# A change to a kernel

A Trainium2 kernel in raw Bass. Each change is traced through the code before it is run; then its result is given, and at the end why.

## The inputs

From the reference program:

~~~python
D_MODEL = 1024
BATCH = 1
SEQ = 256
DEPTH = 2
CHUNK = 64
Q_BLOCK = 128
N_A_LAYERS = DEPTH // 2
N_B_LAYERS = DEPTH - N_A_LAYERS
RWKV_HEAD = 64
RWKV_HEADS = D_MODEL // RWKV_HEAD
DECAY_LORA = 64
ICLR_LORA = 64
GATE_LORA = 160
LNX_EPS = 64e-5
MLA_HEADS = 16
QK_NOPE = 64
QK_ROPE = 32
V_HEAD = 64
Q_LORA = 384
KV_LORA = 256
ROPE_THETA = 10000.0
NEG_INF = -1e30
D_FF = 2816
CONV_W = 3
NORM_EPS = 1e-6
ROPE_THETA_2 = 500000.0
ROPE_FRACTION = 4
N_MIXERS = 2
DIFF_HEAD_DIM = 64
DIFF_HEADS = D_MODEL // (2 * DIFF_HEAD_DIM)
DIFF_V_DIM = 2 * DIFF_HEAD_DIM
DSA_HEAD_DIM = 64
DSA_HEADS = D_MODEL // DSA_HEAD_DIM
DSA_Q_RANK = D_MODEL // 4
IDX_HEADS = 8
IDX_DIM = 64
TOPK_MAX = 256
D_FF_2 = 4 * D_MODEL
N_DIFF_LAYERS = (DEPTH + 1) // 2
N_DSA_LAYERS = DEPTH // 2
_drawn_inputs = setup_inputs
def setup_inputs(seed=0):
    out = dict(first_inputs(seed))
    for name, value in second_inputs(seed + 1).items():
        if name != "x":
            out[name + "_2"] = value
    return out
def setup_inputs(seed=0):
    import zlib
    import numpy as np
    out = dict(_drawn_inputs(seed))
    spreads = {}
    factors = {'ffn_conv_b': 4.873,
     'a_w1': 6.473,
     'a_w2': 6.807,
     'norm_mix_2': 4.338,
     'norm_mlp_2': 3.507,
     'diff_q_norm_2': 8.0,
     'diff_k_norm_2': 8.0,
     'diff_lam_q1_2': 4.913,
     'diff_lam_k1_2': 8.0,
     'diff_subln_2': 5.899,
     'dsa_cq_norm_2': 7.153,
     'dsa_q_norm_2': 8.0,
     'dsa_k_norm_2': 8.0}
    for name, (base, spread) in spreads.items():
        noise = np.random.default_rng([zlib.crc32(name.encode()), seed]).standard_normal(out[name].shape)
        drawn = base * np.exp(spread * noise) if base else spread * noise
        out[name] = __import__('jax').numpy.asarray(drawn.astype(out[name].dtype))
    for name, factor in factors.items():
        out[name] = (out[name] * factor).astype(out[name].dtype)
    return out
~~~

## The kernel

This version passes the check below. Parts that the changes do not touch are left out, as marked.

~~~python
from contextlib import ExitStack
import math
import numpy as np
import concourse.bass as bass
from concourse import mybir
F32 = mybir.dt.float32
F32R = mybir.dt.float32r
I32 = mybir.dt.int32
ALU = mybir.AluOpType
ACT = mybir.ActivationFunctionType
AX_X = mybir.AxisListType.X
P = 128
# ... lines 13 to 15 left out
KT = D // P
# ... lines 17 to 37 left out
E05 = math.exp(-0.5)
LAM_INIT = 0.8 - 0.6 * math.exp(-0.3 * 0)
COLS = [("g0_mix", 8), ("g0_ffn", 8), ("g1_mix", 8), ("g_kv", 8), ("g1_ffn", 8), ("n0_mix", 8),
        ("n0_mlp", 8), ("n1_mix", 8), ("n1_mlp", 8), ("mu", 48), ("w0", 8), ("a0", 8), ("k_k", 8),
# ... lines 42 to 45 left out
CONSTS = [("ident", 128), ("eps", 2), ("blk16", 64), ("sel", 142), ("unit16", 16), ("amask", 384),
# ... lines 47 to 50 left out
CH = 64
NCK = T // CH
def offsets(table):
    at, out = 0, {}
# ... lines 55 to 58 left out
def program(nc, d, out_d):
    COL, NCOL = offsets(COLS)
    ROW, NROW = offsets(ROWS)
    CON, NCON = offsets(CONSTS)
    ctx = ExitStack()
    with ctx:
# ... lines 65 to 70 left out
        def over(name, base, at, shape, dt=F32R):
# ... lines 72 to 74 left out
        ps = ctx.enter_context(nc.psum_tensor("ps", [P, 8, 512], F32))
# ... lines 76 to 83 left out
        rows = sb("rows", [P, NROW])
        con = sb("con", [P, NCON])
# ... lines 86 to 105 left out
        def row(name):
            a, n = ROW[name]
            return rows[:, a:a + n]
        def cst(name):
            a, n = CON[name]
            return con[:, a:a + n]
        ident = cst("ident")
# ... lines 113 to 155 left out
        job_rdy = sem("job_rdy")
# ... lines 157 to 160 left out
        x_done = sem("x_done")
        f1_rdy = sem("f1_rdy")
        gc_rdy = sem("gc_rdy")
        ge_rdy = sem("ge_rdy")
        h_rdy = sem("h_rdy")
        hs_rdy = sem("hs_rdy")
        gate_rdy = sem("gate_rdy")
        half_rdy = sem("half_rdy")
        lo_rdy = sem("lo_rdy")
        xs_rdy = sem("xs_rdy")
        wk = {n: sem("wk_" + n) for n in
# ... lines 172 to 178 stand in the diff
               "k2d", "nab", "clean",
               "nsn", "neven", "nblk",
               "nrep", "nev", "nsol", "ex",
               "bt", "btc",
               "mm", "cpv", "cpa",
               "mean", "cen", "sqr", "rstd", "yn",
               "g", "gx", "cv"]}
        pool_c = sem("pool_c")
        qz_rdy = sem("qz_rdy")
        rs_rdy = sem("rs_rdy")
        uq_in = sem("uq_in")
# ... lines 190 to 262 left out
        JOBS = [("k", 4), ("lora", 2), ("wz", 4), ("r", 4), ("v", 2), ("bonus", 1),
                ("v2", 2), ("bk", 4), ("kvu", 8), ("qu", 8),
                ("qt1", 4), ("din", 8), ("din2", 4), ("sin", 4), ("uqx", 2),
                ("uqq", 4), ("sin2", 6), ("k3", 4)]
        J, NJ = offsets(JOBS)
# ... lines 268 to 270 left out
        def bank(j):
            return 4 + j % 4
# ... lines 273 to 289 left out
        def jobs_use(name, per_slot):
            def put(a0, n, j0):
                for s in range(n):
                    a_last[a0 + s] = (job_rdy, j0 + per_slot * (s + 1))
# ... lines 294 to 296 left out
        jobs_use("w_v", 2)(a_at["w_v"] + 1, 1, J["v2"][0])
# ... lines 298 to 303 left out
        for w, n in [("wo0", 2), ("ffn0", 11), ("wo1", 2), ("ffn1", 11), ("din", 6), ("wo2", 2),
                     ("mlp0", 8), ("sin", 5), ("wo3", 2), ("mlp1", 8)]:
            for c in range(n):
# ... lines 307 to 313 left out
                if w in ("din", "sin"):
                    a_free.append((job_rdy, in_job(w, c) + 2))
# ... lines 316 to 326 left out
        def a_half(w, slot, half):
            if w.startswith("ffn"):
                return ringA[:, slot, :].rearrange("p (k j n) -> p k j n", k=KT, j=2)[
                    :, :, :, half * P:(half + 1) * P]
            return ringA[:, slot, :].rearrange("p (k n) -> p k n", k=KT)[
# ... lines 332 to 345 left out
        AR = ARf.rearrange("p (k c j t) -> p k c j t", k=KT, c=NCK, j=2)
        ARg = ARf.rearrange("p (g j t) -> p g j t", g=KT * NCK, j=2)
# ... lines 348 to 350 left out
        bon = c(32)
# ... lines 352 to 355 left out
        lm = dl[:, T:T + KT * NCK]
# ... lines 357 to 361 left out
        kwl = [over("kwl0", "arena", 6144, [P, 2048]), over("kwl1", "rows", 1024, [P, 2048])]
# ... lines 363 to 365 left out
        def k_unit(s):
            if s < 2:
                return by_k(ringA[:, 1, 2048 * s:2048 * s + 2048])
            return by_k(vtok if s == 2 else rows[:, 3072:5120])
        vxh, vxl = over("vxh", "xn", 0, [P, KT, T]), over("vxl", "ringB", 0, [P, KT, T])
        vwh = [over("vwh%d" % i, base, at, [P, 2048])
               for i, (base, at) in enumerate((("arena", 12288), ("rows", 1024),
                                               ("ringB", 4096), ("ringB", 6144)))]
        def v_half(ap, i):
            return ap[:, (a_at["w_v"] + i // 2) % 2, 2048 * (i % 2):2048 * (i % 2) + 2048]
        btk = R[2].rearrange("p (j c) -> p j c", j=2)
        eN = kT_
        hflat = hT[:, :, :].rearrange("p k t -> p (k t)")
# ... lines 379 to 385 stand in the diff
        nprod, nprod1 = rows[:, 3072:3312], rows[:, 3312:3552]
        COLUMNS = [[15, 14, 3], [13, 12, 7], [11, 10, 9, 2], [8, 6, 5, 4, 1]]
        REP = {}
        for b_, widths in enumerate(COLUMNS):
            o_ = 512 * b_
            for w_ in widths:
                REP[BLK - 1 - w_] = (b_, o_, w_)
                o_ += H * w_
        Sst = [xn[:, 1, 512 * i:512 * i + 512] for i in range(2)]
        k2 = xx
        bT = aT
        ytok = hflat
# ... lines 398 to 412 left out
        def head_rows(i):
            return slice(CH * i, CH * i + CH)
# ... lines 415 to 423 left out
        c.at = 6528
# ... lines 425 to 435 left out
        c.at = 20480
# ... lines 437 to 439 left out
        m_v = rows[:, ROW["lnx_w"][0]:ROW["lnx_w"][0] + 2048].rearrange("p (t n) -> p t n", t=2)
# ... lines 441 to 460 left out
        c.at = 18432
# ... lines 462 to 467 left out
        KT8 = rows[:, 0:2048].rearrange("p (k t) -> p k t", k=8)
# ... lines 469 to 484 left out
        c.at = 16384
# ... lines 486 to 491 left out
        s_sq = rows[:, 2048:6144]
        s_uq = rows[:, 0:3072].rearrange("p (k n) -> p k n", k=2)
        s_uqh, s_uql = over("s_uqh", "rows", 3072, [P, 2, 1536]), over("s_uql", "rows", 0, [P, 2, 1536])
# ... lines 495 to 503 left out
        def fm(ap):
            return ap.rearrange("p (k t) -> p k t", k=KT)
# ... lines 506 to 516 left out
        for c_ in range(NCK):
            u_, more = 2 * c_, c_ < NCK - 1
# ... lines 519 to 545 left out
        def _(sp):
            xd = d["x"].rearrange("(t p) n -> p t n", p=P)
            sp.dma_start(x[:, 0, :], xd[:, 0, :]).then_inc(x_in, 16)
            sp.dma_start(con[:, 0:EARLY], d["con"][:, 0:EARLY]).then_inc(early_in, 16)
# ... lines 550 to 552 left out
            sp.dma_start(con[:, EARLY:], d["con"][:, EARLY:]).then_inc(con_in, 16)
# ... lines 554 to 560 left out
            def ffn_loads(w, gate_up):
                n = INST.index(w)
                a0, g0 = a_at[w], G0[w]
                def load_a(ch, par=None):
                    par = ch if par is None else par
                    ap = (a0 + par) % 2
                    if isinstance(ch, int):
                        s, v = a_last[a0 + ch - 2]
# ... lines 569 to 615 left out
            for dst, src in [(g2a_sb, d["a_g2"][0:P, :]),
                             *[(g2b_sb[32 * c:32 * c + 32, :], d["a_g2"][P:GLORA, :])
                               for c in range(NCK)]]:
                sp.dma_start(dst, src).then_inc(late_in, 16)
            sp.wait_ge(kp["wl"], 4)
            for dst, src in [(spread, d["spread"]),
                             *[(rows[head_rows(i), 4 * D:],
# ... lines 623 to 630 left out
            sp.wait_ge(wk["ex"], NCK)
            sp.dma_start(rows[:, 0:4 * D], d["rows"].to_broadcast([P, 4 * D])
# ... lines 633 to 655 left out
        def _(pe):
# ... lines 657 to 659 left out
            def turn_heads(name, half):
# ... lines 661 to 666 left out
                for t in range(NT):
                    for k in range(4 * half, 4 * half + 4):
                        o = (k % 2) * T + t * P
                        last = nc.tensor.transpose(ps[:, tbank(name, k // 2), o:o + P],
                                                   xn[:, t, k * P:(k + 1) * P], ident)
                        if t == 1 and k % 2:
                            last.then_inc(tp_rdy, 1)
            def turn16(name):
                for t in range(NT):
                    if name in XN:
                        pe.wait_ge(xn_rdy, 2 * XN[name] + t + 1)
                    for k in range(KT):
                        o = (k % 2) * T + t * P
                        dst = ps[:, tbank(name, k // 2), o:o + P]
                        if name in LATE:
# ... lines 682 to 685 left out
                            last = nc.tensor.transpose(dst, x[:, t, k * P:(k + 1) * P], ident)
# ... lines 687 to 692 left out
                        else:
                            last = nc.tensor.transpose(dst, xn[:, t, k * P:(k + 1) * P], ident)
                        if t == 1 and k % 2:
                            last.then_inc(tp_rdy, 1)
            def turn_tokens():
                rdy = 2 * XN["o0"]
                for c in range(NCK):
                    pe.wait_ge(*((wk["gx"], 1), (xn_rdy, rdy + 1), (wk["gx"], 2), (xn_rdy, rdy + 2))[c])
                    for p in range(KT):
                        o = (p % 2) * T + c * CH
                        for i in range(2):
                            r = head_rows(i)
                            last = mm(ps[r, tbank("o0", p // 2), o:o + CH],
                                      xnflat[r, c * 512 + p * CH:c * 512 + p * CH + CH],
                                      ident[r, CH * i:CH * i + CH], start=True, stop=True)
                        if c == NCK - 1 and p % 2:
                            last.then_inc(tp_rdy, 1)
            def warm(n):
                for _ in range(n):
                    mm(ps[:, 7, 0:P], ident, ident, start=True, stop=True)
            def keep(n, b):
                for _ in range(n):
                    mm(ps[:, b, 0:T], ident, con[:, 0:T], start=True, stop=True)
# ... lines 716 to 718 left out
            def job_bank(j):
                if j >= 4:
                    pe.wait_ge(job_out, j - 3)
                return bank(j)
            def token_jobs(a, j0, src, kts, chunks):
# ... lines 724 to 726 left out
                for n in chunks:
                    for t in range(NT):
                        b = job_bank(j)
# ... lines 730 to 733 left out
                        last.then_inc(job_rdy, 1)
# ... lines 735 to 795 left out
            def split_jobs(a, j0, name=None, between=None, inside=None):
                banks = (0, 1) if name else (job_bank(j0), job_bank(j0 + 1))
                split_slot(a, banks, name, job_rdy, between, inside)
# ... lines 799 to 904 left out
                chunk_walk(pe, w, step)
                if nf == 2:
                    second(NCH[w] - 1, 1, last_one=True)
            def feature_job(a0, j0, s, xi):
                a, j = a0 + s // 2, j0 + s
                if s % 2 == 0:
                    wait_a(a)
                b = job_bank(j)
                for q in range(2):
                    for k in range(KT):
                        o = k * 512 + (2 * (s % 2) + q) * P
# ... lines 916 to 929 stand in the diff
                        pe.wait_ge(vp["xl" if n else "xh"], 1)
                    for k in range(KT):
                        i = 2 * slot + k // 4
# ... lines 933 to 947 stand in the diff
                pe.wait_ge(wk["azo"], 1)
                for k in range(KT):
                    a0 = CON["sel"][0] + 14 - 2 * k
                    for j in range(4):
                        o = k * T + j * CH
                        last = mm(ps[32 * j:32 * j + 32, 0, 0:CH], con[:, a0:a0 + 32],
                                  xnflat[:, o:o + CH], start=(k == 0), stop=(k == KT - 1))
                last.then_inc(wk["ksum"], 1)
            def key_factors():
                pe.wait_ge(late_in, 16 * 8)
                pe.wait_ge(wk["kinv"], 1)
                pe.wait_ge(wk["azo"], 4)
                for k in range(KT):
                    for j in range(4):
                        r = slice(32 * j, 32 * j + 32)
                        last = mm(ps[:, j, k * CH:k * CH + CH], spread[r, k * P:(k + 1) * P],
                                  kinv[r, :], start=True, stop=True)
                last.then_inc(wk["kall"], 1)
            def block_products(half):
# ... lines 967 to 969 left out
                for c in (2 * half, 2 * half + 1):
                    for k in range(KT):
                        for i in range(2):
                            r = head_rows(i)
                            last = mm(ps[r, c, k * CH:k * CH + CH],
                                      fm(bT)[r, k, c * CH:c * CH + CH], AR[r, k, c, 0, :],
# ... lines 976 to 990 left out
            def token_turn(b, src, c):
                for p in range(KT):
                    for i in range(2):
                        r = head_rows(i)
                        last = mm(ps[r, b, p * CH:p * CH + CH], fm(src)[r, p, c * CH:c * CH + CH],
                                  ident[r, CH * i:CH * i + CH], start=True, stop=True)
# ... lines 997 to 1002 left out
            def key_part(s, q, part):
# ... lines 1004 to 1007 left out
                b = job_bank(J["k"][0] + s)
# ... lines 1009 to 1021 left out
            last.then_inc(job_rdy, 1)
            for s in range(1, 4):
# ... lines 1024 to 1026 left out
                last.then_inc(job_rdy, 1)
# ... lines 1028 to 1031 left out
            b = job_bank(j)
            for k in range(KT):
                for i in range(2):
# ... lines 1035 to 1037 left out
                    last = mm(ps[i * LORA:(i + 1) * LORA, b, 0:T], ringA[:, a % 2, o:o + LORA],
                              fm(MIXES[i][1])[:, k, :], start=(k == 0), stop=(k == KT - 1))
            last.then_inc(job_rdy, 1)
            b = job_bank(j + 1)
            xi = fm(MIXES[2][1])
# ... lines 1043 to 1048 left out
            for k in range(KT):
                o = k * wl + 2 * LORA + P
                for c in range(NCK):
                    last = mm(ps[32 * c:32 * c + 32, b, T:T + CH], ringA[:, a % 2, o:o + 32],
                              xi[:, k, c * CH:c * CH + CH], start=(k == 0), stop=(k == KT - 1))
            last.then_inc(job_rdy, 1)
            pe.wait_ge(const_in, 16 * 4)
            pe.wait_ge(job_out, J["lora"][0] + 1)
            for s in range(4):
                b = job_bank(J["wz"][0] + s)
                for q in range(2):
                    k = 2 * s + q
                    for i, (wsb, b2, done) in enumerate(((w2_sb, b, job_rdy), (a2_sb, s, wk["az"]))):
                        last = mm(ps[:, b2, q * T:(q + 1) * T], wsb[:, k * P:(k + 1) * P],
                                  lT[i * LORA:(i + 1) * LORA, 0:T], start=True, stop=True)
                        if q:
                            last.then_inc(done, 1)
            pe.wait_ge(xs_rdy, 10)
            for s in range(4):
                feature_job(a_at["w_r"], J["r"][0], s, fm(MIXES[4][1]))
                if s == 0:
                    key_sums()
                if s == 1:
                    key_factors()
            for half in range(2):
# ... lines 1074 to 1081 stand in the diff
            pe.wait_ge(wk["ops"], 1)
            for src in (bT, k2):
                for c in range(2):
                    token_turn(job_bank(j), src, c).then_inc(job_rdy, 1)
                    j += 1
            pe.wait_ge(wk["nev"], 8)
            for m, src in enumerate((bT, k2)):
                token_turn(2 + m, src, 2).then_inc(wk["bt"], 1)
            def need(u, name):
                pe.wait_ge(*EV_N[u, name])
            def gate_part(c, i, left, right, first):
                return mm(ps[head_rows(i), c, :], left,
# ... lines 1094 to 1099 left out
            def gates_narrow(cs):
                for i in range(2):
                    for c in cs:
                        r = slice(32 * c, 32 * c + 32)
# ... lines 1104 to 1106 left out
            for u, name in ORDER:
# ... lines 1108 to 1139 left out
                for q in range(4):
                    p = 4 * l + q
                    fq = slice(q * CH, q * CH + CH)
                    fp = slice(p * CH, p * CH + CH)
                    j0 = slice(2 * q * CH, 2 * q * CH + CH)
                    j1 = slice(2 * q * CH + CH, 2 * q * CH + 2 * CH)
                    v = chunk(vtok, c)[:, fp]
                    toks = slice(c * CH, c * CH + CH)
                    if name == "nb":
                        for i in range(2):
                            r = head_rows(i)
                            last = mm(ps[r, b, j0], fm(bT)[r, p, toks], AR[r, p, c, 1, :],
                                      start=True, stop=True)
                        for i in range(2):
                            r = head_rows(i)
                            last = mm(ps[r, b, j1], AR[r, p, c, 0, :], fm(bT)[r, p, toks],
                                      start=True, stop=True)
                    elif name == "sk":
                        for i in range(2):
                            r = head_rows(i)
                            last = mm(ps[r, b, 2 * q * CH:2 * q * CH + 2 * CH], fm(k2)[r, p, toks],
                                      AR[r, p, c, :, :].rearrange("p j t -> p (j t)"),
                                      start=True, stop=True)
                    elif name in ("MT", "y0", "h1", "h2", "h3"):
# ... lines 1164 to 1168 left out
                        for i in range(2):
                            r = head_rows(i)
                            last = mm(ps[r, b, fq], left[r], right[r], start=True, stop=True)
                    elif name == "rhs":
                        if c:
                            for i in range(2):
                                r = head_rows(i)
                                mm(ps[r, b, fq], AR[r, p, c, 0, :], S[r, fp], start=True, stop=False)
                        for i in range(2):
                            r = head_rows(i)
                            last = mm(ps[r, b, fq], AK[r, j0], v[r], start=(c == 0), stop=True)
                    elif name == "S":
                        for i in range(2):
                            r = head_rows(i)
                            mm(ps[r, b, fq], btk_at(1, c)[r, fp], v[r], start=True, stop=False)
                        for i in range(2):
                            r = head_rows(i)
                            last = mm(ps[r, b, fq], btk_at(0, c)[r, fp], L["u1"][r, fq],
                                      start=False, stop=True)
                    else:
                        if c:
                            for i in range(2):
                                r = head_rows(i)
                                mm(ps[r, b, fq], AR[r, p, c, 1, :], S[r, fp], start=True, stop=False)
                        for i in range(2):
                            r = head_rows(i)
                            mm(ps[r, b, fq], AK[r, j1], v[r], start=(c == 0), stop=False)
                        for i in range(2):
                            r = head_rows(i)
# ... lines 1198 to 1213 left out
            def small_turn(b0, src, kts, n):
                pe.wait_ge(pre["tsm"], n)
                for k in range(kts):
                    for t in range(NT):
                        o = (k % 2) * T + t * P
                        last = nc.tensor.transpose(ps[:, b0 + k // 2, o:o + P],
                                                   src[:, t, k * P:(k + 1) * P], ident)
# ... lines 1221 to 1243 left out
            def up(j0, w, cols_, hi, lo, wh, wl, n):
                for left, right, rdy in ((hi, wh, None), (lo, wh, dn["tl"]), (hi, wl, dn["lo"])):
                    if rdy is not None:
                        pe.wait_ge(rdy, n[0] if rdy is dn["tl"] else n[1])
                    for j in range(4):
                        if rdy is None:
                            job_bank(j0 + j)
                        t, o = j % 2, cols_[j // 2]
                        for k in range(len(wh)):
                            last = mm(ps[:, bank(j0 + j), 0:w], left[:, k, t * P:(t + 1) * P],
# ... lines 1254 to 1256 left out
                        if right is wl:
                            last.then_inc(job_rdy, 1)
            def heads_turn(s0, n, src, h0):
                for s in range(s0, s0 + n):
                    if 4 <= s < 10:
                        pe.wait_ge(dn["kto"], s - 3)
                    for i in range(4):
                        h, t = h0 + 2 * (s - s0) + i // 2, i % 2
                        last = nc.tensor.transpose(ps[0:QD, turn_at(s), i * P:(i + 1) * P],
                                                   src[:, t, h, :], ident)
                    last.then_inc(dn["kt"], 1)
            def turn_blocks(j0, blocks):
                for jj in range((len(blocks) + 1) // 2):
                    b = job_bank(j0 + jj)
                    for i in range(2 * jj, min(2 * jj + 2, len(blocks))):
                        src, w = blocks[i]
                        for t in range(NT):
                            o = (i % 2) * T + t * P
                            last = nc.tensor.transpose(ps[0:w, b, o:o + P], src(t), ident)
                    last.then_inc(job_rdy, 1)
            def attend(layer, qt, kt, v, dv, softs, values=None, behind_first=None,
# ... lines 1278 to 1290 left out
                def turn(h):
# ... lines 1292 to 1300 left out
                    for i in range(3):
                        last = nc.tensor.transpose(ps[:, b, i * P:(i + 1) * P],
                                                   pr[:, (per * h) % 4, i * P:(i + 1) * P], ident)
# ... lines 1304 to 1378 left out
            def last_job(b):
                return max(j for j in range(J["din2"][0] + 2) if bank(j) == b)
            def turn_pairs(j, banks):
                for i, b in enumerate(banks):
                    for k in (2 * i, 2 * i + 1):
                        for t in range(NT):
                            o = (k % 2) * T + t * P
                            last = nc.tensor.transpose(ps[:, b, o:o + P],
                                                       d_p[:, j, t, k * P:(k + 1) * P], ident)
                    last.then_inc(pre["dt"], 1)
            def value_part(half, left, right, first=False, last=None):
                a = a_at["din"] + 5
                for t in range(NT):
                    if first and t == 1:
                        pe.wait_ge(job_out, last_job(V5[1]) + 1)
                    for k in range(4 * half, 4 * half + 4):
                        o = (k % 4) * 512
                        ins = mm(ps[:, V5[t], :], left[:, k, t * P:(t + 1) * P],
                                 right[:, half, o:o + 512], start=(first and k == 0),
                                 stop=(last is job_rdy and k == KT - 1))
                    if last is job_rdy:
                        ins.then_inc(job_rdy, 1)
                if last is a_used:
                    ins.then_inc(a_used, 1)
            def values(part):
# ... lines 1404 to 1409 left out
                else:
                    pe.wait_ge(al_rdy, n + 1)
                    value_part(1, hTh, Al, last=job_rdy)
# ... lines 1413 to 1438 left out
            def turn_aside(b0, blocks):
                for i, src in enumerate(blocks):
                    for t in range(NT):
                        o = (i % 2) * T + t * P
                        last = nc.tensor.transpose(ps[:, b0 + i // 2, o:o + P], src(t), ident)
# ... lines 1444 to 1475 left out
            for j, off in ((J["uqx"][0], 1024), (J["uqq"][0], 0), (J["uqq"][0] + 2, 512)):
                for t in range(NT):
                    b = job_bank(j + t)
# ... lines 1479 to 1486 left out
                    last.then_inc(job_rdy, 1)
# ... lines 1488 to 1490 left out
            keep(2, job_bank(J["k3"][0]))
# ... lines 1492 to 1503 left out
        def _(act):
# ... lines 1505 to 1510 left out
            eps = con[:, CON["eps"][0]:CON["eps"][0] + 1]
            eps_l = con[:, CON["eps"][0] + 1:CON["eps"][0] + 2]
# ... lines 1513 to 1546 left out
            def turned(name, gain, gain2=None):
                n = TI[name]
                for k in range(4, 8):
# ... lines 1550 to 1555 left out
                    else:
                        nc.scalar.copy(hT[:, k, :], src).then_inc(ha_rdy, 1)
# ... lines 1558 to 1584 left out
            def res_norm(mi):
# ... lines 1586 to 1589 left out
                def summed(t, half):
                    o = slice(512 * half, 512 * half + 512)
# ... lines 1592 to 1603 left out
            def job(j, *copies, b=None):
                act.wait_ge(job_rdy, j + 1)
                for f in copies:
                    last = f(ps[:, bank(j) if b is None else b, :])
                last.then_inc(job_out, 1)
            def turned_split(name, gain=None, pairs_=range(4)):
                n = TI[name]
                for b in pairs_:
                    act.wait_ge(tp_rdy, 4 * n + b + 1)
                    if gain is None:
                        last = nc.scalar.copy(hTh[:, 2 * b:2 * b + 2, :].rearrange("p k t -> p (k t)"),
# ... lines 1615 to 1619 left out
            def round_slot(a, half):
# ... lines 1621 to 1624 left out
                nc.scalar.copy(k_half(Ah[:, half, :], a, 0), k_half(ringA[:, a % 2, :], a, half)
                               ).then_inc(ah_rdy, 1)
            def round_a(w, ch, par, half):
                a0, g0 = a_at[w], G0[w]
                ap = (a0 + par) % 2
                act.wait_ge(a_loaded[ap], ch * 16 + (32 * ((a0 + par) // 2 + 1) - 16 * par))
                if not isinstance(ch, int) or ch >= 1:
                    act.wait_ge(f1_rdy, ch * 2 + (2 * g0 + half - 1))
                nc.scalar.copy(a_split(w, Ah, half), a_half(w, ap, half)).then_inc(ah_rdy, 1)
            def round_b(w, ch, par, half):
# ... lines 1635 to 1639 left out
                nc.scalar.copy(Bh[:, half, 0:n], ringB[:, bp, half * n:(half + 1) * n]
# ... lines 1641 to 1644 left out
            def ffn(w, gelu, then=None, norm_name=None):
# ... lines 1646 to 1648 left out
                def step(ch, par):
                    last = isinstance(ch, int) and ch == NCH[w] - 1
                    for half in range(2):
# ... lines 1652 to 1656 left out
                        if not gelu or not (start or end):
# ... lines 1658 to 1661 left out
                            nc.scalar.copy(gup if gelu else hsum, ps[:, b:b + 2, c0:c0 + T]
# ... lines 1663 to 1677 left out
                    if then == "sin" and isinstance(ch, int) and ch == NCH[w] - 2:
                        act.wait_ge(uq_in, 16)
                        for k in range(2):
                            nc.scalar.copy(s_uqh[:, k, :], s_uq[:, k, :]).then_inc(uq["hi"], 1)
# ... lines 1682 to 1696 left out
            def turned_keys(j):
                for s in range(4):
                    job(j + s, lambda p: nc.scalar.copy(
                        KT8[:, 2 * s:2 * s + 2, :].rearrange("p k t -> p (k t)"), p))
            def feature_copies(j, dst, parts):
                for s in parts:
                    o = dst[:, 512 * s:512 * s + 512]
                    job(j + s, lambda p, o=o: nc.scalar.copy(o, p))
            def v_copies(j, half):
                for t in range(NT):
                    o = vtok[:, t * D + half * 512:t * D + half * 512 + 512]
                    job(j + t, lambda p, o=o: nc.scalar.copy(o, p))
            def k_round(s):
                act.wait_ge(k_in[s], 16)
                if s >= 2:
                    act.wait_ge(job_rdy, J["k"][0] + s - 1)
                nc.scalar.copy(by_k(kwh[:, s % 2, :]), k_unit(s)).then_inc(kp["wh"], 1)
# ... lines 1714 to 1718 left out
            for half in range(2):
                k_round(half)
                o = slice(4 * half, 4 * half + 4)
                act.wait_ge(xs_rdy, half + 1)
                nc.scalar.copy(kxh[:, o, :], fm(MIXES[3][1])[:, o, :]).then_inc(kp["xh"], 1)
# ... lines 1724 to 1730 left out
            job(j, lambda p: A_(lT[0:LORA, 0:T], p[0:LORA, 0:T], ACT.Tanh),
                lambda p: nc.scalar.copy(lT[LORA:2 * LORA, 0:T], p[LORA:2 * LORA, 0:T]))
            job(j + 1, lambda p: A_(sigg[:, 0:T], p[:, 0:T], ACT.Sigmoid),
                lambda p: A_(sigg[:, T:T + CH], p[:, T:T + CH], ACT.Sigmoid))
            j = J["wz"][0]
            for s in range(4):
                job(j + s, *[lambda p, q=q: A_(fm(zs)[:, 2 * s + q, :], p[:, q * T:(q + 1) * T],
                                               ACT.Sigmoid, bias=col("w0", 2 * s + q))
                             for q in range(2)])
            for s in range(4):
                act.wait_ge(wk["az"], s + 1)
                for q in range(2):
                    last = A_(fm(aT)[:, 2 * s + q, :], ps[:, s, q * T:(q + 1) * T], ACT.Sigmoid,
                              bias=col("a0", 2 * s + q))
# ... lines 1745 to 1747 left out
            A_(kinv, ps[:, 0, 0:CH], ACT.Sqrt).then_inc(wk["kroot"], 1)
            def r_copy(s):
                job(J["r"][0] + s, lambda p: nc.scalar.copy(rT[:, 512 * s:512 * s + 512], p))
            def v_copy(j, half, t):
                o = 256 * half
                job(j + t, *[lambda p, c2=c2, i=i: nc.scalar.copy(
                    chunk(vtok, 2 * t + c2)[head_rows(i), o:o + 256].rearrange("p (q n) -> p q n", q=4),
                    p[head_rows(c2), :].rearrange("p (q i n) -> p q i n", q=4, i=2)[:, :, i, :])
                    for c2 in range(2) for i in range(2)])
            def v_round(i, free=None, n=1):
# ... lines 1758 to 1761 left out
                nc.scalar.copy(vwh[i][:, :], v_half(ringA, i)).then_inc(vp["wh"], 1)
            def even_blocks(half):
                act.wait_ge(wk["nsn"], half + 1)
                for b in range(4):
                    r = slice(32 * b, 32 * b + 32)
                    o = 32 * (b % 2)
                    last = nc.scalar.copy(
# ... lines 1769 to 1772 left out
            def rows_copy(ch):
                if ch:
                    act.wait_ge(wk["nsol"], ch)
                for b, widths in enumerate(COLUMNS):
                    act.wait_ge(wk["nrep"], 4 * ch + b + 1)
                    n = H * sum(widths)
                    nc.scalar.copy(nrep[:, 512 * b:512 * b + n], ps[:, b, 0:n]
# ... lines 1780 to 1782 left out
            A_(eQ, zs, ACT.Exp).then_inc(wk["exp"], 1)
            r_copy(1)
            act.wait_ge(wk["k2d"], 1)
            A_(eN, Lc, ACT.Exp, scale=-1.0).then_inc(wk["exp"], 1)
            r_copy(2)
            v_round(0, wk["exp"], 1)
            v_round(1)
            act.wait_ge(wk["nab"], 1)
            act.wait_ge(xs_rdy, 12)
            nc.scalar.copy(vxh[:, :, :], fm(MIXES[5][1])).then_inc(vp["xh"], 1)
            r_copy(3)
            for half in range(2):
                even_blocks(half)
            A_(ARg[:, :, 1, :], Lc.rearrange("p (g t) -> p g t", t=CH), ACT.Exp).then_inc(wk["exp"], 1)
            A_(cl, cl, ACT.Exp).then_inc(wk["exp"], 1)
            v_round(2, job_rdy, J["r"][0] + 4)
# ... lines 1799 to 1806 stand in the diff
            j = J["bk"][0]
            for m in range(2):
                for s in range(2):
                    o = btk[:, m, s * 512:(s + 1) * 512]
                    job(j, lambda p, o=o: nc.scalar.copy(o, p))
                    j += 1
            for m in range(2):
                act.wait_ge(wk["bt"], m + 1)
                nc.scalar.copy(btk_at(m, 2), ps[:, 2 + m, :]).then_inc(wk["btc"], 1)
            def gn_square(c):
                act.wait_ge(wk["cen"], c + 1)
# ... lines 1818 to 1820 left out
            for u, name in ORDER:
# ... lines 1822 to 1828 left out
                nc.scalar.copy(dst, ps[:, lane_bank(u, name), 0:256]).then_inc(wk["cpa"], 1)
# ... lines 1830 to 1839 left out
            act.wait_ge(wk["g"], NCK)
# ... lines 1841 to 1852 left out
            def round_m(i, rdy, n):
                act.wait_ge(rdy, n)
                nc.scalar.copy(MW[i][0], MW[i][1]).then_inc(dn["hi"], 1)
# ... lines 1856 to 1858 left out
            def head_roots(half):
                o = slice(4 * half, 4 * half + 4)
# ... lines 1861 to 1863 left out
            def attend(layer, softs):
                s_, pr, pT = soft(softs)
# ... lines 1866 to 1868 left out
                def turned_p(h):
                    act.wait_ge(pre["pt"], h0 + h + 1)
                    nc.scalar.copy(pT[:, (h0 + h) % 2, :], ps[:, turn_bank(h0, h, diff), 0:384]
# ... lines 1872 to 1879 left out
                for u in range(16):
# ... lines 1881 to 1886 left out
                    A_(pr[:, i, 0:P], s_[:, (u0 + u) % 3, 0:P], ACT.Exp, bias=nm[:, 0:1],
                       scale=-1.0, accum_out=sm[:, 0:1])
                    A_(pr[:, i, P:384], s_[:, (u0 + u) % 3, P:384], ACT.Exp, bias=nm[:, 1:2],
                       scale=-1.0, accum_out=sm[:, 1:2]).then_inc(pre["e"], 1)
                    if diff and u % 2 and u >= 3:
                        turned_p(u // 2 - 1)
                        if u == 7:
                            for t in range(NT):
                                act.wait_ge(job_rdy, J["din2"][0] + 3 + t)
# ... lines 1896 to 1941 left out
            for q in range(4):
# ... lines 1943 to 1945 left out
                for t in range(NT):
                    def kpart(p):
                        return nc.scalar.copy(m_k[:, t, 4 * q:4 * q + 4, 0:64],
                                              p.rearrange("p (h n) -> p h n", h=4)[:, :, 0:64])
                    def vpart(p):
                        return nc.scalar.copy(
                            m_v[:, t, q * 256:(q + 1) * 256].rearrange("p (h n) -> p h n", h=4),
                            p.rearrange("p (h n) -> p h n", h=4)[:, :, 64:128])
                    job(j, kpart, vpart)
                    j += 1
            j = J["qu"][0]
            for q in range(4):
                for t in range(NT):
                    job(j, lambda p: nc.scalar.copy(m_q[:, t, 4 * q:4 * q + 4, :],
# ... lines 1960 to 1962 left out
            for s in range(4):
                job(J["qt1"][0] + s, lambda p: nc.scalar.copy(
                    m_QT[0:QD, 2 * s:2 * s + 2, :].rearrange("p h t -> p (h t)"), p[0:QD, :]))
            for s in range(8, 12):
                act.wait_ge(dn["kt"], s + 1)
                h = 2 * s - 8
                nc.scalar.copy(m_QT[0:QD, h:h + 2, :].rearrange("p h t -> p (h t)"),
# ... lines 1970 to 1992 left out
            for s in range(5):
# ... lines 1994 to 2002 left out
                for t in range(NT):
                    job(in_job("din", s) + t, lambda p: scaled(
# ... lines 2005 to 2009 left out
            for i, b in enumerate((0, 2, 3, 5)):
                diff_turned(5 + i, b, lambda p: nc.scalar.copy(
# ... lines 2012 to 2030 left out
            def sin_out(s):
                w = min(512, DSA_IN - 512 * s)
                for t in range(NT):
                    job(in_job("sin", s) + t,
# ... lines 2035 to 2047 left out
            for t in range(NT):
                job(J["uqx"][0] + t, lambda p: nc.scalar.copy(s_qi[:, t, :], p))
            for q in range(2):
                for t in range(NT):
                    job(J["uqq"][0] + 2 * q + t,
                        lambda p: nc.scalar.copy(s_q[:, t, q * 512:(q + 1) * 512], p))
            head_root("sq", 0)
            for s in range(2):
                aside(2 + s, s, lambda p: nc.scalar.copy(
                    s_QIT[:, 2 * s:2 * s + 2, :].rearrange("p h t -> p (h t)"), p))
            aside(4, 2, lambda p: nc.scalar.copy(s_KIT, p[:, 0:T]))
# ... lines 2059 to 2087 left out
        def _(pool):
# ... lines 2089 to 2094 left out
            def head_gains():
# ... lines 2096 to 2101 left out
                a = CON["turned"][0]
                for name in ("dqk", "sqk"):
                    ins = G.tensor_scalar(col(name, 0), col(name, 0), con[:, a:a + 1],
                                          con[:, a + 1:a + 2], ALU.mult, ALU.add)
# ... lines 2106 to 2138 left out
            def with_bonus(c, dst):
                v = chunk(vtok, c)
                link(G.tensor_tensor(groups(dst), groups(v), bc(bon[:, 8 * c:8 * c + 8], 2, 64), ALU.mult))
                return G.tensor_tensor(dst, dst, row("lnx_b")[:, 0:512], ALU.add)
            def group_norm(c):
# ... lines 2144 to 2147 left out
                link(with_bonus(c, chunk(vtok, c)))
# ... lines 2149 to 2173 left out
            with_bonus(3, bv3).then_inc(wk["yn"], 1)
# ... lines 2175 to 2207 left out
        def _(dve):
# ... lines 2209 to 2221 left out
            def norm(name, tiles=range(NT)):
                for t in () if name in LATE else tiles:
                    dve.wait_ge(rms_rdy, 2 * NI[name] + t + 1)
                    link(V.reciprocal(st[:, 4 + t:5 + t], st[:, 2 + t:3 + t]))
                    V.tensor_scalar(diag[:, t, :], ident, st[:, 4 + t:5 + t], None, ALU.mult
# ... lines 2227 to 2241 left out
            def rest_part(w, part):
                o = slice(4 * part, 4 * part + 4)
# ... lines 2244 to 2253 left out
            def res_norm(mi, gain, following, w):
                lo, hi = slice(0, 512), slice(512, D)
# ... lines 2256 to 2278 left out
            def res_late(mi, gain):
                lo, hi = slice(0, 512), slice(512, D)
# ... lines 2281 to 2454 left out
            xf = fm(xx)
# ... lines 2456 to 2459 left out
            def mix(n_, half):
                i, buf = MIXES[n_]
                for k in range(4 * half, 4 * half + 4):
                    last = V.scalar_tensor_tensor(fm(buf)[:, k, :], xf[:, k, :],
# ... lines 2464 to 2477 left out
            for half in range(2):
                o = slice(4 * half, 4 * half + 4)
                dve.wait_ge(kp["xh"], half + 1)
                V.tensor_tensor(kxl[:, o, :], fm(MIXES[3][1])[:, o, :], kxh[:, o, :].bitcast(F32),
# ... lines 2482 to 2489 left out
            inv = con[:, CON["inv2"][0]:CON["inv2"][0] + 8]
# ... lines 2491 to 2514 left out
            dve.wait_ge(job_rdy, J["lora"][0] + 1)
            for s in range(4):
                dve.wait_ge(job_out, J["k"][0] + s + 1)
                for k in (2 * s, 2 * s + 1):
                    ins = V.tensor_scalar(fm(kkb)[:, k, :], fm(kT_)[:, k, :], col("k_k", k), None,
# ... lines 2520 to 2545 left out
            V.reciprocal(kinv, kinv).then_inc(wk["kinv"], 1)
# ... lines 2547 to 2558 left out
            dve.wait_ge(wk["exp"], 1)
# ... lines 2560 to 2564 left out
            dve.wait_ge(wk["exp"], 2)
# ... lines 2566 to 2608 left out
            r_products(3).then_inc(wk["rkp"], 1)
            dve.wait_ge(wk["rkp"], 1)
            link(V.tensor_tensor(k2, k2, eN, ALU.mult))
            dve.wait_ge(wk["exp"], 4)
# ... lines 2613 to 2716 left out
            def attend(layer, dv, softs, scale, add):
                s_, pr, _ = soft(softs)
# ... lines 2719 to 3019 left out
def constants():
    con, ncon = offsets(CONSTS)
# ... lines 3022 to 3047 left out
def kernel(**inputs):
# ... lines 3049 to 3069 left out
    con, masks = constants()
# ... lines 3071 to 3109 left out
~~~

## The check

Each version is built for the chip and then run in the instruction-level simulator with its race detector on. The run must end, and the outputs must be finite and agree with the reference within bounds. A version can fail by a data race, a semaphore race, a deadlock, NaN or inf, wrong values, a read of memory that it has not written, or a refusal by the build. The simulator fills memory that was never written with NaN and refuses most reads of bytes that still belong to an earlier tile.

## Change 1, to the kernel above

~~~diff
--- before.py
+++ after.py
@@ -172,7 +172,7 @@
               ["ang", "cs",
                "sq", "rkp",
                "lc", "kkn",
-               "exp",
+               "exp", "bsum", "bsc",
                "ops", "clr",
                "az", "azo",
                "ksum", "kroot", "kinv", "kall",
@@ -379,7 +379,7 @@
         xnflat = xn[:, :, :].rearrange("p t n -> p (t n)")
         eQ = xnflat
         spread, picks = rows[:, 3072:4096], lo2[:, 0:(BLK - 1) * P]
-        kinv = rows[:, 0:CH]
+        kinv, bsum = rows[:, 0:CH], rows[:, CH:2 * CH]
         nblk = [rows[:, o:o + 256].rearrange("p (h n) -> p h n", h=H) for o in (256, 3552)]
         X = rows[:, 512:1024].rearrange("p (c h n) -> p c h n", c=2, h=H)
         nrep = rows[:, 1024:3072]
@@ -916,14 +916,7 @@
                         last = mm(ps[:, b, q * T:(q + 1) * T], ringA[:, a % 2, o:o + P],
                                   xi[:, k, :], start=(k == 0), stop=(k == KT - 1))
                 last.then_inc(job_rdy, 1)
-            def bonus_part(b, p, c, i):
-                o, s_ = c * KT + p, CON["sel"][0] + 14 + i
-                return mm(ps[head_rows(i), b, o:o + 1], fm(hflat)[:, p, c * CH:c * CH + CH],
-                          con[:, s_:s_ + 1], start=True, stop=True)
-            def value_job(slot, j, t, with_bonus=False):
-                if with_bonus:
-                    pe.wait_ge(wk["rkp"], 1)
-                    b2 = job_bank(J["bonus"][0])
+            def value_job(slot, j, t):
                 b = job_bank(j + t)
                 for n, (x_, low) in enumerate(((vxh, False), (vxl, False), (vxh, True))):
                     if n < 2:
@@ -933,15 +926,27 @@
                         w = v_half(ringAl, i) if low else vwh[i][:, :]
                         if k % 4 == 0 and n != 1:
                             pe.wait_ge(vp["wl" if low else "wh"], i + 1)
-                        if with_bonus and n < 2:
-                            for q in range(2):
-                                for h in range(2):
-                                    ins = bonus_part(b2, k, 2 * n + q, h)
-                            if n and k == KT - 1:
-                                ins.then_inc(job_rdy, 1)
                         last = mm(ps[:, b, :], x_[:, k, t * P:(t + 1) * P],
                                   w[:, (k % 4) * 512:(k % 4) * 512 + 512],
                                   start=(n == 0 and k == 0), stop=(low and k == KT - 1))
+                last.then_inc(job_rdy, 1)
+            def bonus_sums():
+                pe.wait_ge(wk["rkp"], 1)
+                b = job_bank(J["bonus"][0])
+                for k in range(KT):
+                    a0 = CON["sel"][0] + 14 - 2 * k
+                    for c in range(NCK):
+                        last = mm(ps[32 * c:32 * c + 32, b, 0:CH], con[:, a0:a0 + 32],
+                                  fm(hflat)[:, k, c * CH:c * CH + CH],
+                                  start=(k == 0), stop=(k == KT - 1))
+                last.then_inc(wk["bsum"], 1)
+            def bonus_turn():
+                b = bank(J["bonus"][0])
+                pe.wait_ge(wk["bsc"], 1)
+                for c in range(NCK):
+                    for i in range(2):
+                        last = mm(ps[head_rows(i), b, CH + c * KT:CH + (c + 1) * KT], bsum,
+                                  ident[:, 32 * c + i:32 * c + 16 + i:2], start=True, stop=True)
                 last.then_inc(job_rdy, 1)
             def key_sums():
                 pe.wait_ge(wk["sq"], 1)
@@ -1074,8 +1079,10 @@
                 block_products(half)
             for t in range(NT):
                 value_job(0, J["v"][0], t)
+            bonus_sums()
             block_rows(0)
-            value_job(1, J["v2"][0], 0, with_bonus=True)
+            bonus_turn()
+            value_job(1, J["v2"][0], 0)
             block_rows(1)
             value_job(1, J["v2"][0], 1)
             j = J["bk"][0]
@@ -1799,8 +1806,10 @@
             v_round(3)
             v_copy(J["v"][0], 0, 0)
             v_copy(J["v"][0], 0, 1)
+            act.wait_ge(wk["bsum"], 1)
+            nc.scalar.copy(bsum, ps[:, bank(J["bonus"][0]), 0:CH]).then_inc(wk["bsc"], 1)
             rows_copy(0)
-            job(J["bonus"][0], lambda p: nc.scalar.copy(bon, p[:, 0:32]))
+            job(J["bonus"][0], lambda p: nc.scalar.copy(bon, p[:, CH:CH + 32]))
             v_copy(J["v2"][0], 1, 0)
             rows_copy(1)
             v_copy(J["v2"][0], 1, 1)
~~~

### Trace

1. Hunks in order.
- Semaphores `wk["bsum"]` and `wk["bsc"]` are added.
- `bsum = rows[:, 64:128]` is added beside `kinv = rows[:, 0:64]`.
- `bonus_part` and the `with_bonus` branch of `value_job` go, with their wait on `wk["rkp"]`, their `job_bank` call and their `job_rdy` increment.
- `bonus_sums` writes the bonus bank, columns 0:64. `bonus_turn` reads `bsum` and `ident` and writes columns 64:96 of that bank.
- The PE order becomes v, `bonus_sums`, `block_rows(0)`, `bonus_turn`, v2.
- ACT copies PSUM to `bsum` before `rows_copy(0)`, and later copies `p[:, 64:96]` to `bon`.

2. Job numbers. From `JOBS`: k 0-3, lora 4-5, wz 6-9, r 10-13, v 14-15, bonus 16, v2 17-18, bk 19-22. `bank(j) = 4 + j % 4` gives bonus bank 4, v banks 6 and 7, v2 banks 5 and 6, bk banks 7, 4, 5, 6. `job_bank(16)` waits for `job_out >= 13`, so job 12 (`r_copy(2)`), the last user of bank 4, has been copied out. `r_copy(2)` stands well before the new ACT wait.

3. Does `job_rdy` keep its order? The v jobs bring it to 15 and 16. `bonus_sums` increments only `wk["bsum"]`. `bonus_turn` brings it to 17, then v2 gives 18 and 19. ACT's `job(16, ...)` waits for 17, and the release of w_v's second slot asks for `J["v2"][0] + 2 = 19`. Every count matches. `value_job` keeps one increment at its end, and the context line that used to follow it now ends `bonus_turn`.

4. What do the sums hold? For k, the stationary slice begins at sel column 14 - 2k and is 32 wide. The old code used columns 14 and 15 as the head masks, so these land at output rows 2k and 2k+1. k=0: rows 0, 1. k=3: rows 6, 7. k=7: slice from column 0, rows 14, 15. The largest column is 14 + 31 = 45, below 142. Chunk c goes to partitions 32c..32c+31, so row 32c + 2k + i holds head 2k+i over 64 tokens. `key_sums` uses the identical slices, so the wide slice must select nothing but the two heads there also.

5. Accumulation. k is outermost and c inner, so four groups are open together in bank 4. They sit at partitions 0, 32, 64 and 96, one quadrant each. The Trainium skill's PSUM page puts the zero region at bank × quadrant, so `start` for one c does not clear another's bits. All 32 rows of each quadrant are written, hence the [128, 64] copy reads no unwritten element.

6. The turn. `bsum` is [128, 64] stationary and `ident[:, 32c+i : 32c+16+i : 2]` is [128, 8] moving. Output (t, p) is `bsum[32c+i+2p, t]`, head 2p+i of chunk c. The old target was column c*KT + p on `head_rows(i)`; the new one is 64 + c*8 + p, read back through `p[:, CH:CH+32]`. c=0,i=0: identity columns 0..14. c=1,i=1: 33..47. c=3,i=1: 97..111, inside 128. Output is 64 partitions from 0 or 64. Each product is one start/stop write, so clearing bits harms no open sum. Columns 64:96 do not touch 0:64.

7. Operand legality. `con` feeds both sides of matmuls elsewhere, and `kinv`, also a slice of `rows`, is written by ACT from PSUM and used in matmul. `bsum` has the same tensor and type. The moving stride of 2 is a plain free-dimension step. The extra identity product can add only rounding of the matmul's type; `mm` is left out, but the sums passed through it before.

8. Bank ordering between engines. PE writes bank 4, then ACT waits for `wk["bsum"]`, whose increment is on the last matmul; matmuls finish in program order. PE returns to bank 4 only after `wk["bsc"]`, attached to the copy itself. ACT's second read follows `job_rdy` 17. The next PE write to bank 4 is job 20, whose `job_bank` needs `job_out` 17. In between, `block_rows(0)` delivers into banks 0-3, as `rows_copy` shows with `ps[:, b, ...]`. Its body is left out.

9. Is `hflat` ready and still intact? `bonus_sums` waits for `wk["rkp"]`, set by `r_products(3)` on DVE, whose queue is FIFO. The read now comes earlier than before, and any writer that waited for the bonus job still waits for a signal issued after the reads. No overwrite is exposed.

10. Bytes of `bsum`. `kinv` ends at 64, `nblk[0]` starts at 256, X at 512, `nrep` at 1024, and the `rows` weight views start at 1024 or 3072. Columns 64:128 are free among the printed views. The late DMA into `rows[:, 0:4*D]` waits for `wk["ex"]` 4. The `nrep` and `nsol` counts are split over two row passes, and the second follows `bonus_turn` on PE; the `ex` producers are left out, but extraction of the finished solution fits after that pass. Earlier tenants of 64:128 are not visible.

11. Can the moved `rkp` wait deadlock? PE now needs `rkp` before `block_rows(0)`, and ACT needs `bsum` before `rows_copy(0)`. `r_products(3)` needs r job 13, copied by `r_copy(3)` before both new waits. A cycle would need DVE to wait for the first row pass before `r_products(3)`. After `rkp`, DVE waits for `exp` 4, which ACT signals before `rows_copy(0)`; that suits a solve placed later, but lines 2566-2608 are left out, so this is not proven.

12. Do ACT's new instructions block a producer? ACT waits for `bsum` after `v_copy` of jobs 14 and 15, and PE issues `bonus_sums` right after those jobs. PE's `bonus_turn` waits for `bsc`, issued before `rows_copy(0)`. Two passes, no cycle between PE and ACT.

13. Weighing. Layout, counts, bank use and the handshake close on printed lines. The riskiest new access is PE's read of `bsum`, closed by `pe.wait_ge(wk["bsc"], 1)`. What remains is the DVE order before `rkp` and unseen users of `rows[:, 64:128]`, neither showing a fault. A pass is expected.

Verdict before the run: it passes the check (chance of passing: 77 in 100).

### Result

The version passed the check. It also gave the right result on a Trainium2 chip.

## Why change 1 passed

A near version failed with a data race:

~~~text
PsumBankConflict: PSUM bank conflict (core 0): PE WRITE(ps) and the earlier PE WRITE(ps) both use PSUM bank 4, partitions 0-31, and nothing orders them: the earlier instruction is PE instruction #586 and engine PE is only synchronized with PE instructions through #570. PSUM collision: two Tensor Engine matmuls from different row tiles (stationary operands at SBUF partitions 0 and 32, tiling mode 32x64) write the same PSUM bank quadrant (partitions 0-63 and 0-63) without ordering. The PE array runs different row tiles of one tiling mode concurrently; on trn2 this is NRT error 1004 (PSUM_COLLISION) at 4 or more fp32 columns per matmul and silently wrong sums at 1-2 columns.
[cut]
~~~

From that version to this one:

~~~diff
--- before.py
+++ after.py
@@ -945,8 +945,7 @@
                 pe.wait_ge(wk["bsc"], 1)
                 for c in range(NCK):
-                    r = slice(32 * c, 32 * c + 32)
                     for i in range(2):
-                        last = mm(ps[head_rows(i), b, CH + c * KT:CH + (c + 1) * KT], bsum[r, :],
-                                  ident[r, 32 * c + i:32 * c + 16 + i:2], start=True, stop=True)
+                        last = mm(ps[head_rows(i), b, CH + c * KT:CH + (c + 1) * KT], bsum,
+                                  ident[:, 32 * c + i:32 * c + 16 + i:2], start=True, stop=True)
                 last.then_inc(job_rdy, 1)
             def key_sums():
~~~

The easiest place to break is `bonus_turn`. For one `i`, all four `c` write `ps[head_rows(i), b, ...]` in bank 4, in the same 64 partitions, with no wait between them. This version passes `bsum` and `ident[:, ...]` whole, so every product contracts over 128 partitions and uses one row tile.

The near version took `bsum[r, :]` and `ident[r, ...]` with `r = slice(32 * c, 32 * c + 32)`. Its message names stationary operands at partitions 0 and 32, mode 32x64, both writing partitions 0-63 of bank 4. That is likely `c` = 0 and 1 at `i` = 0. Eight fp32 columns per product is above the message's limit of 4 for error 1004.

The rule stands in the message and in the Trainium skill's PSUM page: different row tiles of one tiling mode may not write one bank and quadrant at the same time, and software must order them.

The full contraction keeps the values, because each identity column has a single one and `bonus_sums` writes all 32 rows in each of four quadrants, so every other product is zero times a finite number. `key_factors` does slice rows by `32 * j`, but sends each `j` to its own bank, `ps[:, j, ...]`.

The trace in hindsight. Steps 5 and 6 decided it: four quadrants for the sums, 128-row operands for the turn. Neither asks which row tile a product uses, so the nearest danger went unnamed; step 13 calls the read of `bsum` riskiest.
Step 10 is false: "Columns 64:128 are free among the printed views" and weight views "start at 1024 or 3072". `KT8 = rows[:, 0:2048]`, `s_uq = rows[:, 0:3072]` and `s_uql` at 0 all cover them.
Steps 8, 9, 10 and 11 lean on left-out bodies: `block_rows`, the writers of `hflat`, the `ex` producers, `r_products` and the DVE lines. The pass settles, for the simulated run, the deadlock doubt of step 11 and the doubt over `rows[:, 64:128]`.

To carry over. When small matmuls share a PSUM bank and quadrant, check the start partition and height of the stationary operand: slicing it by 32 rows makes different row tiles, which in one tiling mode need an order or separate banks or quadrants. Contracting over all 128 partitions with a selecting identity avoids this, if every row holds finite data.
